# Reordering the router softmax, score transposes and top-k rounds inside the output-projection loop

A Trainium2 kernel in raw Bass, reviewed for correctness before it was run.

## The reference

~~~python
import math
import jax, jax.numpy as jnp
from jax import lax
import numpy as np
D_MODEL = 1024
BATCH = 1
SEQ = 1024
DEPTH = 1
DEC_BATCH = 1
DEC_SEQ = 256
PAST_LEN = 128
GRID_W = 64
D_MIX = D_MODEL
NA_HEADS = 8
NA_HEAD_DIM = D_MIX // 2 // NA_HEADS
NA_KH = 8
NA_KW = 16
DIFF_HEADS = 4
DIFF_HALF_DIM = D_MIX // 2 // DIFF_HEADS // 2
DIFF_V_DIM = 2 * DIFF_HALF_DIM
W_NA = NA_HEADS * NA_HEAD_DIM
W_DIFF = DIFF_HEADS * DIFF_V_DIM
D_IN = 3 * W_NA + 3 * W_DIFF
Q_BLOCK = 128
T5_BUCKETS = 32
T5_MAX_DIST = 128
N_EXPERTS = 16
CAPACITY_FACTOR = 2
D_EXPERT = 2816
EPS = 1e-6
kernel_name = 'hymba_na_diff_ec_encoder'
def rms_norm(x, w):
    xf = x.astype(jnp.float32)
    y = xf * lax.rsqrt(jnp.mean(xf * xf, axis=-1, keepdims=True) + EPS)
    return (y * w.astype(jnp.float32)).astype(x.dtype)
def t5_bucket(rel):
    nb = T5_BUCKETS // 2
    max_exact = nb // 2
    n = jnp.abs(rel)
    large = max_exact + (jnp.log(jnp.maximum(n, 1).astype(jnp.float32) / max_exact)
                         / math.log(T5_MAX_DIST / max_exact) * (nb - max_exact)).astype(jnp.int32)
    large = jnp.minimum(large, nb - 1)
    return jnp.where(rel > 0, nb, 0) + jnp.where(n < max_exact, n, large)
def neighbourhood_attention(q, k, v, rpb, norm_w):
    B, T = q.shape[0], q.shape[1]
    rows = T // GRID_W
    kh = min(NA_KH, rows)
    r = jnp.arange(rows)
    row_start = jnp.clip(r - kh // 2, 0, rows - kh)
    key_rows = row_start[:, None] + jnp.arange(kh)[None, :]
    c = jnp.arange(GRID_W)
    col_start = jnp.clip(c - NA_KW // 2, 0, GRID_W - NA_KW)
    in_win = (c[None, :] >= col_start[:, None]) & (c[None, :] < col_start[:, None] + NA_KW)
    dr = key_rows - r[:, None] + (NA_KH - 1)
    dc = jnp.clip(c[None, :] - c[:, None], -(NA_KW - 1), NA_KW - 1) + (NA_KW - 1)
    bias = rpb[:, dr[:, None, :, None], dc[None, :, None, :]].astype(jnp.float32)
    mask = in_win[:, None, :]
    scale = NA_HEAD_DIM ** -0.5
    def one_seq(args):
        qs, ks, vs = args
        qg = qs.reshape(rows, GRID_W, NA_HEADS, NA_HEAD_DIM)
        kg = ks.reshape(rows, GRID_W, NA_HEADS, NA_HEAD_DIM)[key_rows]
        vg = vs.reshape(rows, GRID_W, NA_HEADS, NA_HEAD_DIM)[key_rows]
        s = jnp.einsum('rqhd,rikhd->hrqik', qg, kg).astype(jnp.float32) * scale + bias
        s = jnp.where(mask, s, -jnp.inf)
        p = jax.nn.softmax(s.reshape(NA_HEADS, rows, GRID_W, kh * GRID_W), axis=-1)
        p = p.reshape(s.shape).astype(vs.dtype)
        o = jnp.einsum('hrqik,rikhd->rqhd', p, vg)
        return o.reshape(T, NA_HEADS, NA_HEAD_DIM)
    o = lax.map(one_seq, (q, k, v))
    o = rms_norm(o, norm_w)
    return o.reshape(B, T, W_NA)
def diff_attention(q, k, v, t5_table, lam_q1, lam_k1, lam_q2, lam_k2, subln_w, lambda_init):
    B, T = q.shape[0], q.shape[1]
    nblk = T // Q_BLOCK
    f32 = jnp.float32
    lam = (jnp.exp(jnp.sum(lam_q1.astype(f32) * lam_k1.astype(f32)))
           - jnp.exp(jnp.sum(lam_q2.astype(f32) * lam_k2.astype(f32))) + lambda_init)
    scale = DIFF_HALF_DIM ** -0.5
    k_pos = jnp.arange(T)
    qb = q.reshape(B, nblk, Q_BLOCK, DIFF_HEADS, 2, DIFF_HALF_DIM).transpose(1, 0, 2, 3, 4, 5)
    def one_block(args):
        q_blk, start = args
        q_pos = start + jnp.arange(Q_BLOCK)
        bias = t5_table[t5_bucket(k_pos[None, :] - q_pos[:, None])]
        bias = bias.transpose(2, 0, 1).astype(f32)[:, None]
        s = jnp.einsum('bqhcd,bkhcd->bhcqk', q_blk, k).astype(f32) * scale + bias
        p = jax.nn.softmax(s, axis=-1)
        a = (p[:, :, 0] - lam * p[:, :, 1]).astype(v.dtype)
        return jnp.einsum('bhqk,bkhe->bqhe', a, v)
    o = lax.map(one_block, (qb, jnp.arange(nblk) * Q_BLOCK))
    o = o.transpose(1, 0, 2, 3, 4).reshape(B, T, DIFF_HEADS, DIFF_V_DIM)
    o = rms_norm(o, subln_w) * (1.0 - lambda_init)
    return o.reshape(B, T, W_DIFF)
def expert_choice_ffn(h, w_router, w_gate, w_up, w_down):
    D = h.shape[-1]
    xt = h.reshape(-1, D)
    n = xt.shape[0]
    cap = CAPACITY_FACTOR * n // N_EXPERTS
    aff = jax.nn.softmax(jnp.einsum('nd,de->ne', xt, w_router).astype(jnp.float32), axis=-1)
    gates, idx = lax.top_k(aff.T, cap)
    def expert(args):
        idx_e, g_e, wg, wu, wd = args
        xe = xt[idx_e]
        he = jax.nn.silu(xe @ wg) * (xe @ wu)
        return (he @ wd) * g_e[:, None].astype(xt.dtype)
    ye = lax.map(expert, (idx, gates, w_gate, w_up, w_down))
    out = jnp.zeros_like(xt).at[idx.reshape(-1)].add(ye.reshape(-1, D))
    return out.reshape(h.shape)
def run_trunk(x, mix_norm_w, w_in, na_rpb, na_norm_w, t5_table, lambda_q1, lambda_k1,
              lambda_q2, lambda_k2, subln_w, w_out, ffn_norm_w, w_router, w_gate, w_up,
              w_down, final_norm_w):
    B, T = x.shape[0], x.shape[1]
    for l in range(DEPTH):
        lambda_init = 0.8 - 0.6 * math.exp(-0.3 * l)
        h = rms_norm(x, mix_norm_w[l])
        proj = jnp.einsum('btd,de->bte', h, w_in[l])
        qa, ka, va, qd, kd, vd = jnp.split(proj, 6, axis=-1)
        ya = neighbourhood_attention(
            qa.reshape(B, T, NA_HEADS, NA_HEAD_DIM), ka.reshape(B, T, NA_HEADS, NA_HEAD_DIM),
            va.reshape(B, T, NA_HEADS, NA_HEAD_DIM), na_rpb[l], na_norm_w[l])
        yb = diff_attention(
            qd.reshape(B, T, DIFF_HEADS, 2, DIFF_HALF_DIM), kd.reshape(B, T, DIFF_HEADS, 2, DIFF_HALF_DIM),
            vd.reshape(B, T, DIFF_HEADS, DIFF_V_DIM), t5_table, lambda_q1[l], lambda_k1[l],
            lambda_q2[l], lambda_k2[l], subln_w[l], lambda_init)
        x = x + jnp.einsum('bte,ed->btd', jnp.concatenate([ya, yb], axis=-1), w_out[l])
        x = x + expert_choice_ffn(rms_norm(x, ffn_norm_w[l]), w_router[l], w_gate[l], w_up[l], w_down[l])
    return rms_norm(x, final_norm_w)
def setup_inputs(seed: int = 0) -> dict:
    key = jax.random.key(seed)
    ks = jax.random.split(key, 20)
    f32 = jnp.float32
    nrm = lambda k, shape, s: (jax.random.normal(k, shape, f32) * s)
    return {
        'x_prompt': nrm(ks[0], (BATCH, SEQ, D_MODEL), 1.0),
        'x_sample': nrm(ks[1], (DEC_BATCH, DEC_SEQ, D_MODEL), 1.0),
        'mix_norm_w': 1.0 + nrm(ks[2], (DEPTH, D_MODEL), 0.02),
        'w_in': nrm(ks[3], (DEPTH, D_MODEL, D_IN), D_MODEL ** -0.5),
        'na_rpb': nrm(ks[4], (DEPTH, NA_HEADS, 2 * NA_KH - 1, 2 * NA_KW - 1), 0.2),
        'na_norm_w': 1.0 + nrm(ks[5], (DEPTH, NA_HEAD_DIM), 0.02),
        't5_table': nrm(ks[6], (T5_BUCKETS, DIFF_HEADS), 0.2),
        'lambda_q1': nrm(ks[7], (DEPTH, DIFF_HALF_DIM), 0.1),
        'lambda_k1': nrm(ks[8], (DEPTH, DIFF_HALF_DIM), 0.1),
        'lambda_q2': nrm(ks[9], (DEPTH, DIFF_HALF_DIM), 0.1),
        'lambda_k2': nrm(ks[10], (DEPTH, DIFF_HALF_DIM), 0.1),
        'subln_w': 1.0 + nrm(ks[11], (DEPTH, DIFF_V_DIM), 0.02),
        'w_out': nrm(ks[12], (DEPTH, D_MIX, D_MODEL), D_MIX ** -0.5),
        'ffn_norm_w': 1.0 + nrm(ks[13], (DEPTH, D_MODEL), 0.02),
        'w_router': nrm(ks[14], (DEPTH, D_MODEL, N_EXPERTS), D_MODEL ** -0.5),
        'w_gate': nrm(ks[15], (DEPTH, N_EXPERTS, D_MODEL, D_EXPERT), D_MODEL ** -0.5),
        'w_up': nrm(ks[16], (DEPTH, N_EXPERTS, D_MODEL, D_EXPERT), D_MODEL ** -0.5),
        'w_down': nrm(ks[17], (DEPTH, N_EXPERTS, D_EXPERT, D_MODEL), D_EXPERT ** -0.5),
        'final_norm_w': 1.0 + nrm(ks[18], (D_MODEL,), 0.02),
    }
def reference(x_prompt, x_sample, mix_norm_w, w_in, na_rpb, na_norm_w, t5_table, lambda_q1,
              lambda_k1, lambda_q2, lambda_k2, subln_w, w_out, ffn_norm_w, w_router, w_gate,
              w_up, w_down, final_norm_w):
    y_prompt = run_trunk(x_prompt, mix_norm_w, w_in, na_rpb, na_norm_w, t5_table, lambda_q1,
                         lambda_k1, lambda_q2, lambda_k2, subln_w, w_out, ffn_norm_w, w_router,
                         w_gate, w_up, w_down, final_norm_w)
    y_sample = run_trunk(x_sample, mix_norm_w, w_in, na_rpb, na_norm_w, t5_table, lambda_q1,
                         lambda_k1, lambda_q2, lambda_k2, subln_w, w_out, ffn_norm_w, w_router,
                         w_gate, w_up, w_down, final_norm_w)
    return (y_prompt, y_sample)
_drawn_inputs = setup_inputs
def setup_inputs(seed=0):
    import zlib
    import numpy as np
    out = dict(_drawn_inputs(seed))
    spreads = {}
    factors = {'na_norm_w': 3.61,
     'lambda_k1': 189.248,
     'lambda_q2': 6.619,
     'lambda_k2': 8.0,
     'subln_w': 5.106,
     'ffn_norm_w': 4.322,
     'final_norm_w': 24.401,
     'lambda_q1': 64.0}
    for name, (base, spread) in spreads.items():
        noise = np.random.default_rng([zlib.crc32(name.encode()), seed]).standard_normal(out[name].shape)
        drawn = base * np.exp(spread * noise) if base else spread * noise
        out[name] = __import__('jax').numpy.asarray(drawn.astype(out[name].dtype))
    for name, factor in factors.items():
        out[name] = (out[name] * factor).astype(out[name].dtype)
    return out
~~~

## The kernel before

This version passed the check below.

Parts that the change does not touch are left out, as marked.

~~~python
import math
import numpy as np
import concourse.bass as bass
from concourse import mybir
from concourse.alu_op_type import AluOpType as ALU
F32 = mybir.dt.float32
F32R = mybir.dt.float32r
BF16 = mybir.dt.bfloat16
U32 = mybir.dt.uint32
ACT = mybir.ActivationFunctionType
AX_X = mybir.AxisListType.X
P = 128
D = 1024
KT = D // P
NPR, NSA = 1024, 256
T = NPR + NSA
TT = T // P
TPR = NPR // P
GW = 64
NA_H, NA_D, NA_KH, NA_KW = 8, 64, 8, 16
NDR, NDC = 2 * NA_KH - 1, 2 * NA_KW - 1
DF_H, DF_V = 4, 128
JOBS = 4
NE, FF = 16, 2816
FT = FF // P
CP, CS = 2 * NPR // NE, 2 * NSA // NE
CT = CP + CS
EPS = 1e-6
SCALE = 0.125
LAMBDA_INIT = 0.8 - 0.6 * math.exp(0.0)
MASKED = -1e30
BIG = 3e38
JOBS8 = 2 * JOBS
NAS = JOBS * TT
STEPS = JOBS8 * TT
CHUNKS = 6
WO_STEP = (3, 6, 8)
LAST = STEPS - TT
GR = NPR // GW
OC = 8
def na_window(t):
    if t >= TPR:
        return TPR, NSA
    first, last = max(t - 1, 0), min(t + 1, TPR - 1)
    return first, (last - first + 1) * P
def na_blocks(t):
    return na_window(t)[1] // P
def row_start(r):
    return min(max(r - NA_KH // 2, 0), GR - NA_KH)
def df_keys(t):
    return (0, NPR) if t < TPR else (NPR, NSA)
# ... lines 52 to 64 left out
F_X = 0
F_TURN, F_OUT, F_WO = attention_fills()
def fill_end(s):
    return F_TURN[s] + -(-step_blocks(s) // 4)
CHUNK = [(1, 0, 512), (1, 512, 512), (1, NPR, NSA), (0, 0, 512), (0, 512, 512), (0, NPR, NSA)]
SHARE = [(0, 0, 4), (0, 4, 8), (1, 0, 4), (1, 4, 8), (2, 0, 8), (3, 0, 4), (3, 4, 8), (4, 0, 4), (4, 4, 8), (5, 0, 8)]
def qk_cols(j, i):
    return (0, 512)[i] + j * P if j < JOBS else 1536 + 512 * i + (j - JOBS) * P
UNIT = {}
UNIT_COLS = []
for _n, _c in ([((j, i), qk_cols(j, i)) for j in range(JOBS + 1) for i in (1, 0)]
               + [(("v", b), 2560 + b * P) for b in (0, 3, 1, 2)]
               + [((j, i), qk_cols(j, i)) for j in range(JOBS + 1, JOBS8) for i in (1, 0)]):
    UNIT[_n] = len(UNIT_COLS)
    UNIT_COLS.append(_c)
V_A, V_B = 0, 2 * TT
V_END = V_B + 2 * TT
NST = 4
NCV = 4
STW = 4096
CVW = 2048
PAIRS = FT // 2
def expert_loads():
    gu = [(w, 512 * b, min(512, FF - 512 * b)) for b in range(-(-FF // 512)) for w in "gu"]
    return gu + [("d", f, n) for n in range(2) for f in (0, 8, 16)]
def expert_pieces():
    gu = [(w, 2 * (b // 2) + (w == "u"), 256 * (b % 2), b) for b in range(PAIRS) for w in "gu"]
    first = 2 * -(-FF // 512)
    down = [("d", first + 3 * n + f // 8, f, min(4, FT - 2 - f) if f < 16 else 3)
            for n in range(2) for f in (0, 4, 8, 12, 16, 19)]
    return gu + down
LOADS, PIECES = expert_loads(), expert_pieces()
NLD, NPC, GU = len(LOADS), len(PIECES), 2 * PAIRS
HALF = (NPC - GU) // 2
PIECE_END = [max(k for k, p in enumerate(PIECES) if p[1] == ld) for ld in range(NLD)]
EVICTS = GU + KT
FIN_EARLY = (7, 8, 9)
FIN_GROUPS = ((7,), (8,), (9,), (0, 1), (2,), (3, 4), (5, 6))
FIN_ORDER = tuple(t for g in FIN_GROUPS for t in g)
SQUARES_AT = {14: (7,), 18: (8,), GU + 1: (9,), NPC - 6: (0, 1, 2), NPC - 5: (3, 4), NPC - 4: (5, 6)}
NORMS_AT = {GU + 2: (8,), GU + 3: (9,), NPC - 6: (0, 1), NPC - 5: (2,), NPC - 4: (3, 4), NPC - 3: (5, 6)}
LOWS_FIRST = (GU + 1, GU + 3, GU + 5, GU + HALF + 2, GU + HALF + 4)
PARTS = 5
EARLY_ROUNDS = {6: ((0, 2), (2, 6)), 7: ((6, 8), (8, 12)), 8: ((12, 14), (14, 16))}
def t5_runs():
    rel = np.arange(-(NPR - 1), NPR)
    n = np.abs(rel)
    large = 8 + (np.log(np.maximum(n, 1).astype(np.float32) / np.float32(8))
                 / np.float32(math.log(16)) * np.float32(8)).astype(np.int32)
    b = np.where(rel > 0, 16, 0) + np.where(n < 8, n, np.minimum(large, 15))
    cuts = [0] + [i for i in range(1, len(b)) if b[i] != b[i - 1]] + [len(b)]
    return [(a, z, int(b[a])) for a, z in zip(cuts, cuts[1:])]
class Own:
    def __init__(self, eng, sem):
        self.eng, self.sem, self.n, self.base = eng, sem, 0, 0
    def __call__(self, ins):
        ins.then_inc(self.sem, 1)
        self.n += 1
    def wait(self):
        self.eng.wait_ge(self.sem, self.base + self.n)
    def loop(self, i, per):
        self.start, self.per, self.base, self.n = self.n, per, i * per, self.n
    def end(self, turns):
        assert self.n - self.start == self.per, (self.n - self.start, self.per)
        self.n, self.base = self.start + turns * self.per, 0
def build(nc, x_prompt, x_sample, mix_norm_w, w_in, na_rpb, na_norm_w, t5_table, lambda_q1,
          lambda_k1, lambda_q2, lambda_k2, subln_w, w_out, ffn_norm_w, w_router, w_gate, w_up,
          w_down, final_norm_w, y_prompt, y_sample):
    xp, xs = x_prompt[0], x_sample[0]
    yp, ys = y_prompt[0], y_sample[0]
    win, wout, wr = w_in[0], w_out[0], w_router[0]
    wg, wu, wd = w_gate[0], w_up[0], w_down[0]
    G_d = nc.dram_tensor("bias_rows", (GW, NA_H * NDR, P + GW), F32).ap()
    F_d = nc.dram_tensor("t5_rows", (DF_H, 2 * NPR), F32).ap()
    W_d = nc.dram_tensor("t5_octets", (DF_H, OC, 2 * TPR - 1, 2 * GR - 1, OC), F32).ap()
    Fs_d = nc.dram_tensor("t5_shifted", (DF_H, P, NSA + 3 * P), F32).ap()
    y_d = nc.dram_tensor("mixed", (T, D), F32).ap()
    hn_d = nc.dram_tensor("ffn_in", (T, D), F32).ap()
    acc_d = nc.dram_tensor("residual", (T, D), F32).ap()
# ... lines 144 to 155 left out
    K = 1024
    BASE = (nc.sbuf_base + 63) // 64 * 64
# ... lines 158 to 172 left out
    V = at("V", [P, TT, 512], F32, 110 * K)
# ... lines 174 to 183 left out
    TB = [at(f"TB{b}", [P, 5, 2, P], F32, (150 + 8 * b) * K) for b in range(2)]
    TS = [at(f"TS{b}", [P, 2, 6, GW], F32, (155 + 8 * b) * K) for b in range(2)]
    TR = [at(f"TR{b}", [P, 2, GR, 3 * OC], F32, (166 + 3 * b) * K) for b in range(2)]
    BS = [at(f"BS{b}", [P, NSA + P], F32, 162 * K + 1536 * b) for b in range(2)]
    BT = [at("BT0", [P, 1920], F32, 166 * K), at("BT1", [P, 1920], F32, 150 * K)]
    E0 = 173 * K + 512
    En = at("En", [P, 4, 3 * P], F32, E0)
    E = at("E", [P, 4, 1024], F32, E0)
    A = at("A", [P, D], F32, 158 * K)
# ... lines 193 to 216 left out
    rsx = after("rsx", [P, 2 * TT], F32)
    nmax = after("nmax", [P, 2 * TT], F32)
    lsum = after("lsum", [P, 2, TT, 2], F32)
    sso = [after(f"sso{b}", [P, TT, 2], F32) for b in range(2)]
    ca = after("ca", [P, 2 * TT], F32)
    cb = after("cb", [P, 2 * TT], F32)
    rl1 = after("rl1", [P, TT], F32)
    cf = after("cf", [P, TT], F32)
    half = after("half", [P, 4 * TT], F32)
# ... lines 226 to 241 left out
    WK = at("WK", [80, 2, 2 * P], F32, 68 * K)
# ... lines 243 to 248 left out
    wrt = at("wrt", [P, KT, NE], F32, 76 * K)
    lg = at("lg", [P, 2, NE], F32, 76 * K + 512)
    eg = at("eg", [P, 2, NE], F32, 76 * K + 640)
    zer = at("zer", [P, NE], F32, 76 * K + 768)
    chosen = at("chosen", [P, 2, TT, NE], BF16, 77 * K)
    tri = at("tri", [P, P], BF16, 77 * K + 640)
# ... lines 255 to 259 left out
    place[0] = R0
    aff = after("aff", [P, TT, NE], F32)
    posm = after("posm", [P, TT, NE + 2], F32)
    NG = after("NG", [P, TT, NE + 2, 8], BF16)
# ... lines 264 to 277 left out
    X = at("X", [P, KT, 2 * CT], F32R, 85 * K)
# ... lines 279 to 301 left out
    S = nc.alloc_psum_tensor("S", [P, 2, 1024], F32)
    PT = nc.alloc_psum_tensor("PT", [P, 2, 512], F32)
    OG = nc.alloc_psum_tensor("OG", [P, 2, 512], F32)
    O, G = OG[:, 0, :], OG[:, 1, :]
# ... lines 306 to 314 left out
    def sem(name):
        return nc.alloc_semaphore(name)
# ... lines 317 to 348 left out
    ss2_ready, rs2_ready = sem("ss2_ready"), sem("rs2_ready")
    logits_ready, logits_neg, logits_exp = sem("logits_ready"), sem("logits_neg"), sem("logits_exp")
    aff_ready, affT_ready = sem("aff_ready"), sem("affT_ready")
    cutoff_ready = sem("cutoff_ready")
    aff_ps, cutoff_ps, chosen_ready, pos_ps = sem("aff_ps"), sem("cutoff_ps"), sem("chosen_ready"), sem("pos_ps")
# ... lines 354 to 380 left out
    def load_src(n):
        e, (w, a, b) = n // NLD, LOADS[n % NLD]
        if w == "d":
            rows = min(8, FT - a) * P
            return wd[e, a * P:a * P + rows, b * 512:(b + 1) * 512].rearrange("(f p) n -> p f n", p=P)
        return (wg if w == "g" else wu)[e, :, a:a + b].rearrange("(k p) f -> p k f", p=P)
    def load_dst(n):
        w, a, b = LOADS[n % NLD]
        if w == "d":
            return stg[:, n % NST, 0:min(8, FT - a) * 512].rearrange("p (f n) -> p f n", n=512)
        return stg[:, n % NST, 0:KT * b].rearrange("p (k f) -> p k f", f=b)
    def piece_load(g):
# ... lines 393 to 405 left out
    with nc.Block() as block:
# ... lines 407 to 551 left out
        def _(pe):
# ... lines 553 to 595 left out
            def scores(s):
# ... lines 597 to 605 left out
                else:
                    k0, nk = df_keys(t)
                    chunks = [(a, a, min(512, nk - a)) for a in range(0, nk, 512)]
                q = slice(t * P, (t + 1) * P)
                for at_, key, ln in chunks:
# ... lines 611 to 731 left out
                for k in range(KT):
                    if t == 0 and c == 0 and k % 2 == 0:
                        pe.wait_ge(wo_split, k // 2 + 1)
                    mm = three(S[:, t % 2, cols], yT_h[:, t % 2, k, :], yT_l[:, t % 2, k, :],
                               wo_h[:, k, cols], wo_l[:, k, cols], k == 0, k == KT - 1)
                if c == 1:
                    mm.then_inc(mixed_ready, 1)
            def router(t):
                pe.wait_ge(turned_copied, wo_fill["h", t] + 2)
                if t == 0:
                    pe.wait_ge(wrt_in, 32)
                    pe.wait_ge(out_read, STEPS)
                else:
                    pe.wait_ge(logits_neg, t)
                for k in range(KT):
                    mm = pe.matmul(G[:, 0:NE], h2T[:, k, :], wrt[:, k, :],
                                   start=(k == 0), stop=(k == KT - 1))
                mm.then_inc(logits_ready, 1)
            def aff_turn(t):
                pe.wait_ge(aff_ready, t + 1)
                if t >= 1:
                    pe.wait_ge(affT_ready, t)
                pe.transpose(O[0:NE, 256:256 + P], aff[:, t, :], identf[:, :]).then_inc(aff_ps, 1)
            y_turn(0)
            values(STEPS - 1)
            for t in range(TT + 2):
                if t < TT:
                    wo_half(t, 0)
                if 1 <= t <= TT:
                    pe.wait_ge(h2_ready, t)
                    for c in range(2):
                        turn(wo_fill["h", t - 1] + c, [h2t[:, b * P:(b + 1) * P] for b in range(4 * c, 4 * c + 4)])
                if t + 1 < TT:
                    y_turn(t + 1)
                if t < TT:
                    wo_half(t, 1)
                if 1 <= t <= TT:
                    router(t - 1)
                if t >= 2:
                    aff_turn(t - 2)
            pe.wait_ge(cutoff_ready, 1)
            pe.transpose(S[:, 0, 0:48], least[:, :], identf[0:48, 0:48]).then_inc(cutoff_ps, 1)
            pe.wait_ge(chosen_ready, 1)
            ranks = S[:, 1, 0:2 * TT * NE].rearrange("p (m t e) -> p m t e", m=2, t=TT)
            def count(out, mat, what, first=False, last=False):
                return pe.matmul(out, mat[:, :], what, start=first, stop=last, skip_group_check=True)
            count(S[:, 1, 0:2 * TT * NE], tri, chosen[:, :, :, :].rearrange("p m t e -> p (m t e)"), first=True)
            for t in range(TPR):
                if t + 1 < TPR:
                    n = TPR - t - 1
                    count(ranks[:, 0, t + 1:TPR, :], one, chosen[:, 0, t, :].unsqueeze(1).to_broadcast([P, n, NE]))
                    count(ranks[:, 1, t + 1:TPR, :], row_le, chosen[:, 1, t, :].unsqueeze(1).to_broadcast([P, n, NE]))
                if t:
                    count(ranks[:, 1, 0:t, :], row_lt, chosen[:, 1, t, :].unsqueeze(1).to_broadcast([P, t, NE]))
                count(ranks[:, 1, 0:TPR, :], one, chosen[:, 0, t, :].unsqueeze(1).to_broadcast([P, TPR, NE]))
            for t in range(TPR, TT):
                if t + 1 < TT:
                    count(ranks[:, :, t + 1:TT, :], one,
                          chosen[:, :, t, :].unsqueeze(2).to_broadcast([P, 2, TT - t - 1, NE]))
                mm = count(ranks[:, 1, TPR:TT, :], one,
                           chosen[:, 0, t, :].unsqueeze(1).to_broadcast([P, TT - TPR, NE]), last=t == TT - 1)
            mm.then_inc(pos_ps, 1)
            def index_list(n):
                pe.wait_ge(onehot_ready, n)
                if n >= 3:
                    pe.wait_ge(y_copied, 4 * (n - 2))
                for t in range(TPR):
                    pe.matmul(PT[:, 0, 0:PARTS], oh[:, t, :], NG[:, t, job(n - 1), 0:PARTS].rearrange("p a b -> p (a b)"),
                              start=(t == 0), stop=(t == TPR - 1))
                for t in range(2):
                    mm = pe.matmul(PT[:, 0, 8:8 + PARTS], ohs[:, t, :],
                                   NG[:, TPR + t, job(n - 1), 0:PARTS].rearrange("p a b -> p (a b)"),
                                   start=(t == 0), stop=(t == 1))
                mm.then_inc(idx_ps, 1)
# ... lines 806 to 946 left out
        def _(act):
# ... lines 948 to 1016 left out
            def exps(s, hf):
# ... lines 1018 to 1021 left out
                act.wait_ge(scores_read, 2 * s + hf + 1)
                act.activation(e, e, ACT.Exp, scale=-1.0, bias=nmax[:, col:col + 1],
                               accum_out=lsum[:, j % 2, t, hf:hf + 1]).then_inc(exp_done, 1)
            def turned_copy(s):
                if s:
                    act.wait_ge(out_ready, s)
                nb = step_blocks(s)
                for n in range(0, nb, 4):
                    m, f = min(4, nb - n), F_TURN[s] + n // 4
                    act.wait_ge(turned, f + 1)
                    act.activation(PTs[:, n:n + m, :], PT[:, f % 2, 0:m * P].rearrange("p (k n) -> p k n", n=P),
# ... lines 1033 to 1085 left out
            for s in range(LAST, STEPS):
                exps(s, 0)
                if s >= LAST + 2:
                    turned_copy(s - 2)
                if s <= LAST + 1:
                    df_out(s - 2)
                if s >= LAST + 3:
                    df_out(s - 3)
                exps(s, 1)
                if s == LAST:
                    turned_copy(s - 1)
                if s % TT in WO_STEP:
                    wo_round(WO_STEP.index(s % TT))
            turned_copy(STEPS - 2)
            df_out(STEPS - 3)
            turned_copy(STEPS - 1)
            df_out(STEPS - 2)
            def y_round(t):
                for c in range(2):
                    f = wo_fill["y", t] + c
                    act.wait_ge(turned, f + 1)
                    act.activation(yT_h[:, t % 2, 4 * c:4 * c + 4, :],
                                   PT[:, f % 2, :].rearrange("p (k n) -> p k n", k=4),
                                   ACT.Copy).then_inc(turned_hi, 1)
            y_round(0)
            df_out(STEPS - 1)
            wo_round(3)
            for t in range(TT + 2):
                if 1 <= t <= TT:
                    act.wait_ge(x2_ready, t)
                    if t >= 2:
                        act.wait_ge(ss2_ready, t - 1)
                    act.activation(sq2[:, :], x2t[:, :], ACT.Square,
                                   accum_out=ssx[:, TT + t - 1:TT + t]).then_inc(ss2_ready, 1)
                if t + 1 < TT:
                    y_round(t + 1)
                if t >= 2:
                    u = t - 2
                    act.wait_ge(logits_neg, u + 1)
                    act.activation(eg[:, u % 2, :], lg[:, u % 2, :], ACT.Exp, scale=-1.0,
                                   bias=nmax[:, u:u + 1], accum_out=lsum[:, 0, u, 0:1]).then_inc(logits_exp, 1)
                if t == TT:
                    act.wait_ge(logits_ready, TT - 1)
                    for c in range(2):
                        f = wo_fill["h", TT - 1] + c
                        act.wait_ge(turned, f + 1)
                        act.activation(h2T[:, 4 * c:4 * c + 4, :], PT[:, f % 2, :].rearrange("p (k n) -> p k n", k=4),
                                       ACT.Copy).then_inc(turned_copied, 1)
            def x_round(n, q, b):
                act.wait_ge(xturned, n)
                if q % 2 == 0:
                    act.activation(X[:, 2 * q:2 * q + 4, CP:CT],
                                   x_banks[b][:, 2 * CP:2 * CP + 4 * CS].rearrange("p (k n) -> p k n", k=4), ACT.Copy)
                act.activation(X[:, 2 * q:2 * q + 2, 0:CP],
                               x_banks[b][:, 0:2 * CP].rearrange("p (k n) -> p k n", k=2),
                               ACT.Copy).then_inc(x_hi, 1)
            def p_round(g):
                n = piece_load(g)
                act.wait_ge(stage_in[n % NST], 16 * (n // NST + 1))
                if g >= NCV:
                    act.wait_ge(pieces_done, g - NCV + 1)
                act.activation(piece_conv(wh, g), piece_stage(g), ACT.Copy).then_inc(rounded, 1)
            def y_copy(e, q):
                act.wait_ge(yturned, 4 * e + q + 1)
                if q == 0 and e:
                    act.wait_ge(scattered, 16 * e)
                    act.wait_ge(scattered_s, 32 * e)
                if q % 2:
                    act.activation(ysm[:, q // 2, :], PT[:, 1, 2 * CP:2 * CP + 4 * CS], ACT.Copy,
                                   scale=gate[:, e % 2, 1:2])
                act.activation(ye[:, 256 * q:256 * q + 256], PT[:, q % 2, 0:256], ACT.Copy,
                               scale=gate[:, e % 2, 0:1]).then_inc(y_copied, 1)
            def fin_square(t):
                n = FIN_ORDER.index(t)
                act.wait_ge(fin_in[t], 16)
                if n:
# ... lines 1162 to 1220 left out
        def _(dve):
# ... lines 1222 to 1253 left out
            def h_lows(t):
                for c in range(2):
                    f = F_X + 2 * t + c
                    dve.wait_ge(turned_hi, f + 1)
                    out = (slice(None), slice(4 * c, 4 * c + 4), slice(t * P, (t + 1) * P))
                    dve.tensor_tensor(hT_l[out], PT[:, f % 2, :].rearrange("p (k n) -> p k n", k=4),
                                      hT_h[out].bitcast(F32), ALU.subtract).then_inc(turned_copied, 1)
            def window_mask():
# ... lines 1262 to 1270 left out
                A, C = msk_w[:, 0, :], msk_w[:, 1, :]
                dve.tensor_scalar(msk_w[:, 2, :], A, -float(NA_KW // 2), None, ALU.is_ge)
                dve.tensor_scalar(msk_w[:, 3, :], C, float(GW - NA_KW), None, ALU.is_ge)
                dve.tensor_scalar(msk_w[:, 4, :], A, float(NA_KW // 2 - 1), None, ALU.is_le)
                own(dve.tensor_scalar(msk_w[:, 5, :], C, float(NA_KW - 1), None, ALU.is_le))
                own.wait()
                dve.tensor_tensor(msk_w[:, 6, :], msk_w[:, 2, :], msk_w[:, 3, :], ALU.max)
# ... lines 1278 to 1320 left out
            own.wait()
            own(dve.tensor_scalar(lam_s[:, 5:6], lam_s[:, 4:5], -LAMBDA_INIT, None, ALU.add))
            def proj_lows(j, c):
                i, t0, ln = CHUNK[c]
# ... lines 1325 to 1337 left out
            def bias_max(s, hf, src, bias, dst):
                col = 2 * (s % TT) + hf
                dve.tensor_tensor_reduce(dst, src, bias, -1.0, BIG, ALU.add, ALU.min,
                                         nmax[:, col:col + 1]).then_inc(scores_read, 1)
            def na_bias(s):
                j, t = s // TT, s % TT
# ... lines 1344 to 1386 left out
            def mix(s):
# ... lines 1388 to 1391 left out
                if s > LAST:
                    dve.wait_ge(turned, fill_end(s - 1))
                own(dve.reciprocal(rl1[:, t:t + 1], lsum[:, j % 2, t, 1:2]))
                own.wait()
                own(dve.tensor_scalar(cf[:, t:t + 1], rl1[:, t:t + 1], lsum[:, j % 2, t, 0:1], lam_s[:, 5:6],
                                      ALU.mult, ALU.mult))
                own.wait()
# ... lines 1399 to 1444 left out
            def y_lows(t):
                for c in range(2):
                    f = wo_fill["y", t] + c
                    dve.wait_ge(turned_hi, 2 * TT + 2 * t + c + 1)
                    out = (slice(None), t % 2, slice(4 * c, 4 * c + 4), slice(None))
                    dve.tensor_tensor(yT_l[out], PT[:, f % 2, :].rearrange("p (k n) -> p k n", k=4),
                                      yT_h[out].bitcast(F32), ALU.subtract).then_inc(turned_copied, 1)
            def affT_copy(t):
                dve.wait_ge(aff_ps, t + 1)
                row, part = 32 * (t // 2 % 2 if t < TPR else 2), t // 4 if t < TPR else 1
                dve.tensor_copy(WK[row:row + NE, part, t % 2 * P:(t % 2 + 1) * P],
                                O[0:NE, 256:256 + P]).then_inc(affT_ready, 1)
            def best_eight(part, rows, r0, r1):
                for r in range(r0, r1):
                    eight = ranked[0:rows, part, 8 * r:8 * r + 8]
# ... lines 1460 to 1463 left out
            def merge(part):
                a, b, out = merges[:, 0, :], merges[:, 1, :], merges[:, 2 + part, :]
                own(dve.tensor_copy(b, ranked[32:48, part, ::-1]))
                own.wait()
                own(dve.tensor_tensor(a, ranked[0:NE, part, :], b, ALU.max))
                own.wait()
                p, q = a, b
                for d in (64, 32, 16, 8, 4, 2, 1):
                    if d == 1:
                        q = out
                    low_, high_ = (x.rearrange("p (g h d) -> p g h d", h=2, d=d) for x in (p, q))
                    dve.tensor_tensor(high_[:, :, 0, :], low_[:, :, 0, :], low_[:, :, 1, :], ALU.max)
                    own(dve.tensor_tensor(high_[:, :, 1, :], low_[:, :, 0, :], low_[:, :, 1, :], ALU.min))
                    own.wait()
                    p, q = q, p
            y_lows(0)
            wo_lows(3)
            dve.wait_ge(wo_split, 3)
            own(dve.memset(WK[:, :, :], 0.0))
            own(dve.memset(least[:, :], 0.0))
            own(dve.memset(zer[:, :], 0.0))
            own.wait()
            for t in range(TT + 2):
                u = t - 1
                if 1 <= t <= TT:
                    dve.wait_ge(mixed_ready, t)
                    dve.wait_ge(xt_in[u % 2], 16 * (u // 2 + 1))
                    if u >= 1:
                        dve.wait_ge(x2_stored, 16 * u)
                        dve.wait_ge(h2_ready, u)
                    own(dve.tensor_tensor(x2t[:, :], S[:, u % 2, :], xt[:, u % 2, :], ALU.add))
                    own.wait()
                    dve.sem_inc(mixed_read, 1)
                    dve.sem_inc(x2_ready, 1)
                    if t in EARLY_ROUNDS:
                        dve.wait_ge(affT_ready, 4)
                        best_eight(0, 48, *EARLY_ROUNDS[t][0])
                    if t == TT:
                        dve.wait_ge(affT_ready, TPR)
                        best_eight(1, 48, 0, 2)
                    dve.wait_ge(rs2_ready, t)
                    if u == 0:
                        dve.wait_ge(wrt_in, 32)
                    if u >= 1:
                        dve.wait_ge(turned, wo_fill["h", u - 1] + 2)
                        dve.wait_ge(h2_stored, 16 * u)
                    dve.scalar_tensor_tensor(h2t[:, :], x2t[:, :], rsx[:, TT + u:TT + u + 1], fwb[:, :],
                                             ALU.mult, ALU.mult).then_inc(h2_ready, 1)
                    for c in range(2 if u < TT - 1 else 0):
                        f = wo_fill["h", u] + c
                        dve.wait_ge(turned, f + 1)
                        if u >= 1 and c == 0:
                            dve.wait_ge(logits_ready, u)
                        dve.tensor_copy(h2T[:, 4 * c:4 * c + 4, :],
                                        PT[:, f % 2, :].rearrange("p (k n) -> p k n", k=4)).then_inc(turned_copied, 1)
                if t + 1 < TT:
                    y_lows(t + 1)
                if t >= 2:
                    u = t - 2
                    dve.wait_ge(logits_ready, u + 1)
                    dve.tensor_tensor_reduce(lg[:, u % 2, :], G[:, 0:NE], zer[:, :],
                                             -1.0, BIG, ALU.add, ALU.min, nmax[:, u:u + 1]).then_inc(logits_neg, 1)
                    dve.wait_ge(logits_exp, u + 1)
                    own(dve.reciprocal(rl1[:, u:u + 1], lsum[:, 0, u, 0:1]))
                    own.wait()
                    dve.tensor_scalar(aff[:, u, :], eg[:, u % 2, :], rl1[:, u:u + 1], None,
                                      ALU.mult).then_inc(aff_ready, 1)
                if t in EARLY_ROUNDS:
                    best_eight(0, 48, *EARLY_ROUNDS[t][1])
                if t == TT - 1:
                    merge(0)
                if t == TT:
                    best_eight(1, 48, 2, 8)
                if t == TT + 1:
                    best_eight(1, 48, 8, 12)
                if t >= 2:
                    affT_copy(t - 2)
            dve.wait_ge(affT_ready, TT)
            best_eight(1, 80, 12, 16)
            dve.tensor_copy(least[32:48, :], ranked[64:80, 1, P - 1:P].to_broadcast([NE, P]))
            merge(1)
            own(dve.tensor_tensor(top2[:, :], merges[:, 2, :], merges[:, 3, ::-1], ALU.max))
            own.wait()
            own(dve.tensor_reduce(cutoff[:, :], top2[:, :], AX_X, ALU.min))
            own.wait()
            dve.tensor_copy(least[0:NE, :], cutoff[:, 0:1].to_broadcast([NE, P])).then_inc(cutoff_ready, 1)
            dve.wait_ge(cutoff_ps, 1)
            for t0, t1, e0 in ((0, TPR, 0), (TPR, TT, 32)):
                lim = S[:, 0, e0:e0 + NE].unsqueeze(1).to_broadcast([P, t1 - t0, NE])
                for m, op in enumerate((ALU.is_gt, ALU.is_equal)):
                    ins = dve.tensor_tensor(chosen[:, m, t0:t1, :], aff[:, t0:t1, :], lim, op)
            ins.then_inc(chosen_ready, 1)
            dve.wait_ge(pos_ps, 1)
            dve.wait_ge(ng_ready, 1)
            dve.wait_ge(chosen_ready, 1)
            own(dve.scalar_tensor_tensor(places[:, :, :, :], chosen[:, :, :, :], -10000.0,
                                         S[:, 1, 0:2 * TT * NE].rearrange("p (m t e) -> p m t e", m=2, t=TT),
                                         ALU.mult, ALU.add))
            own.wait()
            own(dve.tensor_tensor(posm[:, :, 0:NE], places[:, 0, :, :], places[:, 1, :, :], ALU.min))
            own.wait()
            def onehots(n):
                c = job(n - 1)
                if not isinstance(n, int) or n > 1:
                    dve.wait_ge(idx_ps, n - 1)
                dve.tensor_tensor(oh[:, :, :], iotaS[:, :].unsqueeze(1).to_broadcast([P, TPR, P]),
                                   posm[:, 0:TPR, c].to_broadcast([P, TPR, P]), ALU.is_equal)
                for t in range(2):
                    ins = dve.tensor_tensor(ohs[:, t, :].rearrange("p (c n) -> p c n", c=4),
                                            iotaS[:, 0:CS].unsqueeze(1).to_broadcast([P, 4, CS]),
                                            posm[:, TPR + t, c].unsqueeze(1).to_broadcast([P, 4, CS]), ALU.is_equal)
                ins.then_inc(onehot_ready, 1)
            def index_sum(n):
                c = (n - 1) % 2
                dve.wait_ge(idx_ps, n)
                if n >= 3:
                    dve.wait_ge(scattered, 16 * (n - 2))
                    dve.wait_ge(scattered_s, 32 * (n - 2))
                dve.tensor_scalar(idx[:, c, 0:1], PT[:, 0, 0:1], PT[:, 0, 1:2], None, ALU.add)
                dve.tensor_reduce(gate[:, c, 0:1], PT[:, 0, 2:PARTS], AX_X, ALU.add)
                if n == NE:
                    own(dve.tensor_scalar(token[0:CS, :], PT[0:CS, 0, 8:9], PT[0:CS, 0, 9:10], 1.0 / KT, ALU.add, ALU.mult))
                    own.wait()
                    dve.tensor_scalar(idx_acc[0:CS, :], token[0:CS, :], 0.0, None, ALU.add)
                    dve.tensor_scalar(idx_out[0:CS, :], token[0:CS, :], -float(NPR), None, ALU.add)
                for m in range(2):
                    dve.tensor_scalar(idx[:, c, 1 + m:2 + m], PT[:, 0, 8:9], PT[:, 0, 9:10], chunk[:, m:m + 1],
# ... lines 1591 to 1696 left out
        def _(pool):
# ... lines 1698 to 1736 left out
            own(pool.memset(TR[1][:, :, :, :], MASKED))
            own(pool.tensor_scalar(slw[:, :], slw[:, :], 1.0 - LAMBDA_INIT, None, ALU.mult))
            own.wait()
            pool.sem_inc(te_clear, 1)
# ... lines 1741 to 1755 left out
            def bias_tables(j):
# ... lines 1757 to 1761 left out
                own(pool.tensor_tensor(te, te, mask[:, :].unsqueeze(1).to_broadcast([P, 12, GW]), ALU.add))
                for b, u, side in ((0, 0, None), (1, 0, 0), (2, 1, None), (3, 2, 1), (4, 2, None)):
                    out = TB[j % 2][:, b, :, :].rearrange("p h (r c) -> p (h r) c", c=OC)
                    cols = tr[:, :, OC * u:OC * u + OC]
                    if side is None:
                        own(pool.tensor_copy(out, cols))
                    else:
# ... lines 1769 to 1772 left out
            def heads(j, wide, w, col, t0=0, t1=TT):
                n = (t1 - t0) * P // wide
                ls = lsum[:, j % 2, t0:t1, 0:P // wide]
                so = sso[j % 2][:, t0:t1, 0:P // wide]
                a = ca[:, 0:n].rearrange("p (t c) -> p t c", c=P // wide)
# ... lines 1778 to 1821 left out
            def list_constants():
# ... lines 1823 to 1836 left out
                own(pool.iota(NG[:, 0:TPR, :, 1], [[0, TPR], [0, NE + 2]], base=0, channel_multiplier=GW // OC,
                              allow_small_or_imprecise_dtypes=True))
                own(pool.tensor_scalar(less_col[:, :], col_of[:, :], -float(GW // OC), None, ALU.mult))
                own.wait()
                own(pool.tensor_scalar(NG[:, 0:TPR, :, 0], NG[:, 0:TPR, :, 0], col_of[:, 0:1], None, ALU.add))
                own(pool.tensor_scalar(NG[:, 0:TPR, :, 1], NG[:, 0:TPR, :, 1], less_col[:, 0:1], None, ALU.add))
                own.wait()
                own(pool.iota(NG[:, TPR:TT, :, 0], [[KT * P, TT - TPR], [0, NE + 2]], base=KT * NPR, channel_multiplier=0,
# ... lines 1845 to 1860 left out
            def gate_parts(t0, t1):
                a, rest = aff[:, t0:t1, :], g_rest[:, t0:t1, :]
                own(pool.tensor_copy(NG[:, t0:t1, 0:NE, 2], a))
                own.wait()
# ... lines 1865 to 1884 left out
            for t0, t1 in ((0, TPR), (TPR, TT)):
                pool.wait_ge(aff_ready, t1)
                stand()
                gate_parts(t0, t1)
            pool.wait_ge(h2_stored, 16 * TT)
            pool.wait_ge(x2_stored, 16 * TT)
            def gather(n):
                pool.wait_ge(idx_ready, n)
                stand()
                c = (n - 1) % 2
                pool.indirect_dma_start(xe[:, :], None, hn_d,
                                        bass.IndirectOffsetOnAxis(ap=idx[:, c, 0:1], axis=0)).then_inc(gathered, 16)
                for m in range(2):
                    pool.indirect_dma_start(xsm[:, m, :], None, hn_chunks,
                                            bass.IndirectOffsetOnAxis(ap=idx[:, c, 1 + m:2 + m], axis=0)
                                            ).then_inc(gathered_s, 16)
            def last_rows():
# ... lines 1902 to 1904 left out
                c = (NE - 1) % 2
                pool.indirect_dma_start(xe[:, :], None, acc_d,
                                        bass.IndirectOffsetOnAxis(ap=idx[:, c, 0:1], axis=0)).then_inc(last_in, 16)
                pool.indirect_dma_start(xes[:, :], None, acc_d,
                                        bass.IndirectOffsetOnAxis(ap=idx_acc[0:CS, 0:1], axis=0)).then_inc(last_in, 16)
            def x_bf16(n, q):
# ... lines 1911 to 1918 left out
            def scatter(e):
# ... lines 1920 to 1923 left out
                stand()
                pool.indirect_dma_start(acc_d, bass.IndirectOffsetOnAxis(ap=idx[:, e % 2, 0:1], axis=0), ye[:, :], None,
                                        compute_op=ALU.add).then_inc(scattered, 16)
                for m in range(2):
                    pool.indirect_dma_start(acc_chunks, bass.IndirectOffsetOnAxis(ap=idx[:, e % 2, 1 + m:2 + m], axis=0),
                                            ysm[:, m, :], None, compute_op=ALU.add).then_inc(scattered_s, 16)
            def fin_scale(g):
                tiles = FIN_GROUPS[g]
# ... lines 1932 to 1968 left out
            pool.indirect_dma_start(yp, bass.IndirectOffsetOnAxis(ap=idx[:, (NE - 1) % 2, 0:1], axis=0), xe[:, :],
                                    None).then_inc(rows_out, 16)
            pool.wait_ge(fin_out_s, 16 * (TT - TPR))
            pool.wait_ge(rows_done_s, 1)
            stand()
            pool.indirect_dma_start(ys, bass.IndirectOffsetOnAxis(ap=idx_out[0:CS, 0:1], axis=0), xes[:, :],
                                    None).then_inc(rows_out_s, 16)
_INS = ['x_prompt', 'x_sample', 'mix_norm_w', 'w_in', 'na_rpb', 'na_norm_w', 't5_table', 'lambda_q1',
        'lambda_k1', 'lambda_q2', 'lambda_k2', 'subln_w', 'w_out', 'ffn_norm_w', 'w_router', 'w_gate',
        'w_up', 'w_down', 'final_norm_w']
_OUTS = [((1, NPR, D), 'float32'), ((1, NSA, D), 'float32')]
def kernel(**inputs):
# ... lines 1981 to 1986 left out
    for name in _INS:
        a = _np.ascontiguousarray(inputs[name])
        arrays[f"in_{name}_dram"] = a
        args.append(nc.dram_tensor(f"in_{name}_dram", a.shape, _mybir.dt.from_np(a.dtype), kind="ExternalInput").ap())
    for i, (shape, dtype) in enumerate(_OUTS):
        dt = _mybir.dt.from_np(_np.dtype(dtype))
        args.append(nc.dram_tensor(f"out_{i}_dram", shape, dt, kind="ExternalOutput").ap())
# ... lines 1994 to 1998 left out
~~~

## The change

The change shortens the router's path through the loop that does the output projection, the residual add and the FFN norm. The Vector engine now does the softmax of token tile t-2 right after the residual add. The Scalar engine does its Exp before rounding the next `y` tile, and the Tensor engine transposes the affinities before the second `wo_half`. The scores therefore reach `WK` earlier in each trip, so the best-eight rounds start one trip sooner. They are spread over more trips through `ROUNDS_AHEAD` and `ROUNDS_BEHIND`, with the first merge moved from trip 9 to trip 8.

~~~diff
--- before.py
+++ after.py
@@ -104,9 +104,10 @@
 SQUARES_AT = {14: (7,), 18: (8,), GU + 1: (9,), NPC - 6: (0, 1, 2), NPC - 5: (3, 4), NPC - 4: (5, 6)}
 NORMS_AT = {GU + 2: (8,), GU + 3: (9,), NPC - 6: (0, 1), NPC - 5: (2,), NPC - 4: (3, 4), NPC - 3: (5, 6)}
 LOWS_FIRST = (GU + 1, GU + 3, GU + 5, GU + HALF + 2, GU + HALF + 4)
 PARTS = 5
-EARLY_ROUNDS = {6: ((0, 2), (2, 6)), 7: ((6, 8), (8, 12)), 8: ((12, 14), (14, 16))}
+ROUNDS_AHEAD = {6: (0, 5, 6), 7: (0, 11, 12), 10: (1, 5, 6)}
+ROUNDS_BEHIND = {5: (0, 0, 5), 6: (0, 6, 11), 7: (0, 12, 16), 9: (1, 0, 5), 10: (1, 6, 11), 11: (1, 11, 12)}
 def t5_runs():
     rel = np.arange(-(NPR - 1), NPR)
     n = np.abs(rel)
     large = 8 + (np.log(np.maximum(n, 1).astype(np.float32) / np.float32(8))
@@ -762,14 +763,14 @@
                     for c in range(2):
                         turn(wo_fill["h", t - 1] + c, [h2t[:, b * P:(b + 1) * P] for b in range(4 * c, 4 * c + 4)])
                 if t + 1 < TT:
                     y_turn(t + 1)
+                if t >= 2:
+                    aff_turn(t - 2)
                 if t < TT:
                     wo_half(t, 1)
                 if 1 <= t <= TT:
                     router(t - 1)
-                if t >= 2:
-                    aff_turn(t - 2)
             pe.wait_ge(cutoff_ready, 1)
             pe.transpose(S[:, 0, 0:48], least[:, :], identf[0:48, 0:48]).then_inc(cutoff_ps, 1)
             pe.wait_ge(chosen_ready, 1)
             ranks = S[:, 1, 0:2 * TT * NE].rearrange("p (m t e) -> p m t e", m=2, t=TT)
@@ -1116,15 +1117,15 @@
                     if t >= 2:
                         act.wait_ge(ss2_ready, t - 1)
                     act.activation(sq2[:, :], x2t[:, :], ACT.Square,
                                    accum_out=ssx[:, TT + t - 1:TT + t]).then_inc(ss2_ready, 1)
-                if t + 1 < TT:
-                    y_round(t + 1)
                 if t >= 2:
                     u = t - 2
                     act.wait_ge(logits_neg, u + 1)
                     act.activation(eg[:, u % 2, :], lg[:, u % 2, :], ACT.Exp, scale=-1.0,
                                    bias=nmax[:, u:u + 1], accum_out=lsum[:, 0, u, 0:1]).then_inc(logits_exp, 1)
+                if t + 1 < TT:
+                    y_round(t + 1)
                 if t == TT:
                     act.wait_ge(logits_ready, TT - 1)
                     for c in range(2):
                         f = wo_fill["h", TT - 1] + c
@@ -1494,14 +1495,21 @@
                     own(dve.tensor_tensor(x2t[:, :], S[:, u % 2, :], xt[:, u % 2, :], ALU.add))
                     own.wait()
                     dve.sem_inc(mixed_read, 1)
                     dve.sem_inc(x2_ready, 1)
-                    if t in EARLY_ROUNDS:
-                        dve.wait_ge(affT_ready, 4)
-                        best_eight(0, 48, *EARLY_ROUNDS[t][0])
-                    if t == TT:
-                        dve.wait_ge(affT_ready, TPR)
-                        best_eight(1, 48, 0, 2)
+                if t >= 2:
+                    v = t - 2
+                    dve.wait_ge(logits_ready, v + 1)
+                    dve.tensor_tensor_reduce(lg[:, v % 2, :], G[:, 0:NE], zer[:, :],
+                                             -1.0, BIG, ALU.add, ALU.min, nmax[:, v:v + 1]).then_inc(logits_neg, 1)
+                    dve.wait_ge(logits_exp, v + 1)
+                    own(dve.reciprocal(rl1[:, v:v + 1], lsum[:, 0, v, 0:1]))
+                    own.wait()
+                    dve.tensor_scalar(aff[:, v, :], eg[:, v % 2, :], rl1[:, v:v + 1], None,
+                                      ALU.mult).then_inc(aff_ready, 1)
+                if t in ROUNDS_AHEAD:
+                    best_eight(ROUNDS_AHEAD[t][0], 48, *ROUNDS_AHEAD[t][1:])
+                if 1 <= t <= TT:
                     dve.wait_ge(rs2_ready, t)
                     if u == 0:
                         dve.wait_ge(wrt_in, 32)
                     if u >= 1:
@@ -1517,27 +1525,16 @@
                         dve.tensor_copy(h2T[:, 4 * c:4 * c + 4, :],
                                         PT[:, f % 2, :].rearrange("p (k n) -> p k n", k=4)).then_inc(turned_copied, 1)
                 if t + 1 < TT:
                     y_lows(t + 1)
-                if t >= 2:
-                    u = t - 2
-                    dve.wait_ge(logits_ready, u + 1)
-                    dve.tensor_tensor_reduce(lg[:, u % 2, :], G[:, 0:NE], zer[:, :],
-                                             -1.0, BIG, ALU.add, ALU.min, nmax[:, u:u + 1]).then_inc(logits_neg, 1)
-                    dve.wait_ge(logits_exp, u + 1)
-                    own(dve.reciprocal(rl1[:, u:u + 1], lsum[:, 0, u, 0:1]))
-                    own.wait()
-                    dve.tensor_scalar(aff[:, u, :], eg[:, u % 2, :], rl1[:, u:u + 1], None,
-                                      ALU.mult).then_inc(aff_ready, 1)
-                if t in EARLY_ROUNDS:
-                    best_eight(0, 48, *EARLY_ROUNDS[t][1])
-                if t == TT - 1:
+                if 2 <= t < TT:
+                    affT_copy(t - 2)
+                if t in ROUNDS_BEHIND:
+                    dve.wait_ge(affT_ready, 4 if t < 8 else TPR)
+                    best_eight(ROUNDS_BEHIND[t][0], 48, *ROUNDS_BEHIND[t][1:])
+                if t == 8:
                     merge(0)
-                if t == TT:
-                    best_eight(1, 48, 2, 8)
-                if t == TT + 1:
-                    best_eight(1, 48, 8, 12)
-                if t >= 2:
+                if t >= TT:
                     affT_copy(t - 2)
             dve.wait_ge(affT_ready, TT)
             best_eight(1, 80, 12, 16)
             dve.tensor_copy(least[32:48, :], ranked[64:80, 1, P - 1:P].to_broadcast([NE, P]))
~~~

## The check

The check is the build for the chip, then a run in the instruction-level simulator with its race detector on. The run must end, and the outputs must be finite and agree with the reference within bounds. The ways it can end:

A. it passes
B. a data race: two accesses to the same memory (SBUF, PSUM or DRAM) that nothing orders, a PSUM bank conflict among them
C. a semaphore race: a wait that different increments can meet, or an increment or clear that is not ordered with a wait and can change what the wait sees
D. deadlock or hang: instructions wait on each other for ever, whether the build finds the cycle, the simulator stops, or the run times out
E. NaN or inf turns up in an output or on the way
F. wrong values: finite, but they differ from the reference by more than the check allows
G. a read of memory that was never written or still holds another tile's data, or an access out of bounds
H. the build refuses the kernel: no space, an operand or instruction that the hardware rules do not allow, or a check of the builder such as low-precision accumulation
I. the chip stops the program with an error

## The review, before the run

Constants: TT=10, TPR=8, and the loop runs t=0..11 on PE, ACT and DVE.

**Deadlock, the largest risk.** In trip t, DVE now needs two more things before it raises `h2_ready` to t.
- `logits_ready` ≥ t-1 comes from `router(t-2)`, at the end of PE trip t-1. That router needs the `h2T` copies and `logits_neg` ≥ t-2, both from DVE trip t-1.
- `logits_exp` ≥ t-1 comes from ACT trip t. ACT needs `x2_ready` ≥ t, raised just before, and `logits_neg` ≥ t-1, raised by the reduce just before. The Exp no longer stands behind `y_round(t+1)`, which depends on `h2_ready` t through PE's order of turns. Without the ACT move this would be a cycle; with it there is none.

PE's `aff_turn(t-2)` now stands before `wo_half(t, 1)`.
- It needs `aff_ready` ≥ t-1, which DVE raises before `h2_ready` t, already awaited by PE for t ≤ 10.
- It needs `affT_ready` ≥ t-2, from `affT_copy(t-3)` in DVE trip t-1.

DVE's `affT_copy(t-2)` waits for `aff_ps` ≥ t-1. On PE, where t+1 < TT, `y_turn(t+1)` comes right before that transpose, and DVE's `y_lows(t+1)` has already required it.

**Tail trips.**
- At t=10, `aff_turn(8)` needs `affT_ready` 8, from `affT_copy(7)` in DVE trip 9. `router(9)` needs ACT's last `h2T` copy, which follows Exp(8), and Exp(8) needs `logits_neg` 9 from DVE trip 10.
- At t=11, `router(9)`, reduce, Exp, multiply, `aff_turn(9)` and `affT_copy(9)` form a chain. `affT_ready` 9 comes from the end of DVE trip 10. All waits are met.

**Rounds.**
- Part 0 runs 0-5 (t=5), 5-6 and 6-11 (t=6), 11-12 and 12-16 (t=7): sixteen in order. `merge(0)` at t=8 follows.
- Part 1 runs 0-5 (t=9), 5-6 and 6-11 (t=10), 11-12 (t=11), then 12-16 after the loop with 80 rows.
- Part 0 needs tiles 0..3; `affT_copy(3)` runs in trip 5 just before `wait_ge(affT_ready, 4)`.
- Part 1 needs tiles 4..7; `affT_copy(7)` runs in trip 9 before the wait for TPR.
- The AHEAD rounds have no wait of their own, but each follows a BEHIND wait on the same part.
- Tiles 8 and 9 go to rows 64..79, outside the 48-row rounds.

**Buffers.**
- `lg[v%2]`: Exp(v-2) finished, since DVE waited for its `logits_exp`.
- `eg[v%2]`: multiply(v-2) is ordered through `aff_ready`, PE's transpose, `aff_ps` and `affT_copy(v-2)`, all before reduce(v).
- `G`: `router` waits for `logits_neg`.
- `O[0:NE, 256:384]`: ordered by `aff_ps` and `affT_ready`. Its first write still follows `router(0)` and its `out_read` wait.
- `O` and `G` are different PSUM banks. The Trainium skill's PSUM page makes bank by quadrant the collision unit, so the overlap of `affT_copy` with `router` is harmless.
- `x2t` has `own.wait()` before every reader. This is needed because `x2_ready` is raised by `dve.sem_inc`, a sequencer instruction, which by the skill's PSUM page does not wait for the add to complete.
- `yT_h` slots: ACT still passes `x2_ready` t, which implies `wo_half(t-1, 1)` finished, before `y_round(t+1)`.
- `PT` banks: guarded by `turned`, `turned_hi` and `turned_copied`, whose order of increments is unchanged.

**Variables.** `v = t - 2` keeps `u = t - 1` intact for the later `h2t` block. Arithmetic and shapes are unchanged.

**Least trust.** `logits_neg`, `logits_exp` and `aff_ready` now imply less than before: no `h2_ready` t, no `y_lows(t+1)`. An unseen user relying on that implication, or a `merges` buffer sharing bytes with something live until trip 9, would break. The visible waiters (PE, ACT, DVE, Pool's `gate_parts`) need only the named data. `WK` and its neighbours are already in use inside this loop.

A 93%, B 2.5%, C 0.5%, D 2%, E 0.3%, F 1%, G 0.3%, H 0.3%, I 0.1%.

Forecast: A

## The result

The version passed the check. It also gave the right result on a Trainium2 chip.

## Which parts matter

Each of these was run through the same check:

- the change without its part at lines 766 to 766 (from `if t < TT:`) of the kernel before: deadlocked ("DeadlockException: Deadlock detected! / simulate(): machine quiescent with 8 timeline(s) still parked — deadlock: /   core 0 I-27493: parked on SemWait { wait: SyncWait { sync_type: semaphore, id: 172, ant_name: Some("x2_ready"), wait_mode: sem_ge_imm, wait_value: Some(3), wait_reg: None }, receive_overhead_ns: 4 }")

## Why

The version passed the check and was right on a Trainium2 chip. PE, ACT and DVE each run the loop for t = 0 to 11.

**The new early wait on DVE.** In trip t, DVE first raises `x2_ready`. It then runs the reduce of tile t-2, stands at `dve.wait_ge(logits_exp, v + 1)`, and only later raises `h2_ready`. ACT's Exp needs `act.wait_ge(x2_ready, t)` and `act.wait_ge(logits_neg, u + 1)`, both raised above DVE's stand. The Exp now stands before `y_round(t + 1)`, so it waits for nothing later.

The slip here would be to leave ACT in its old order. In trip 2, ACT would stand in `y_round(3)`. That needs PE's `y_turn(3)`, which stands behind `pe.wait_ge(h2_ready, t)` with t = 2. DVE raises `h2_ready` to 2 only after its wait for `logits_exp` 1, and ACT's Exp would stand behind `y_round(3)`. That is a cycle by the printed lines; not run.

**The transpose of the affinities.** PE runs `aff_turn(t - 2)` after `y_turn(t + 1)`. It waits for `aff_ready` t-1, which DVE raises before `h2_ready` t (at t = 11, where there is no `h2_ready`, still before its own `affT_copy(9)`), and for `affT_ready` t-2, from `affT_copy(t - 3)` in DVE trip t-1. DVE's `affT_copy(t - 2)` comes near the end of its trip t, so PE's transpose does not depend on anything after it.

The run with a part left out concerns this call. Line 766 of the kernel before is where the call is inserted, and the deletion of the old call at the end of the trip is a separate place. The natural reading is that no call of `aff_turn` was left. Nothing printed other than that call raises `aff_ps`. In trip 2 DVE passes `y_lows(3)` and then stands in `affT_copy(0)` at `dve.wait_ge(aff_ps, t + 1)`, for 1. It never reaches `dve.sem_inc(x2_ready, 1)` of trip 3. ACT, having finished trip 2, stands at `act.wait_ge(x2_ready, t)` for 3. The tool text names `x2_ready` and `wait_value: Some(3)`, which fits; it prints one of 8 parked timelines and does not name its engine.

So that run shows the call is needed, not that its new place is. With the call at its old place after `router(t - 1)`, a trace of the printed lines finds no cycle: the router's inputs come before `affT_copy` on DVE. Not run.

**The rounds.** Part 0 runs 0–5, 5–6, 6–11, 11–12 and 12–16, and `merge(0)` follows in trip 8. Part 1 runs 0–5, 5–6, 6–11, 11–12 and then 12–16 after the loop. Tile 3 is copied in trip 5 and tile 7 in trip 9, each just before `dve.wait_ge(affT_ready, 4 if t < 8 else TPR)`. The rounds of `ROUNDS_AHEAD` have no wait, but a round of the same part has passed one in an earlier trip. Starting part 0 in trip 4 with that wait would hang DVE, which itself raises `affT_ready` to 4 only in trip 5; without the wait it would rank without tile 3. Not run.

**Reused buffers.** From `router(1)` on, `router` overwrites `G` only after `pe.wait_ge(logits_neg, t)`. The slot of `O` is rewritten only after `affT_ready`. `eg[:, v % 2, :]` is rewritten two tiles later, after `aff_ready`, `aff_ps` and `affT_copy` have passed. `v` keeps `u` whole for the `h2t` lines that follow.

**Not settled by reading.** Where `ranked` and `merges` lie, most of the body of `best_eight`, and the engine that raises `rs2_ready` are left out; only the pass speaks for them. No run shows whether the new order is faster.

## On a chip

The chip gave the right result, so little is left open for these inputs; further chip runs and other inputs are not shown. One risk a simulator pass could leave is timing between engines or between back-to-back Vector instructions. The Trainium skill's VectorE page says the drain after a Vector instruction does not make a same-engine read after a write safe, and names a semaphore among the remedies; the moved softmax has one in `own.wait()` after the reciprocal.

## The review in hindsight

The forecast was right. The deciding step was to ask, for each wait DVE meets before `h2_ready`, who raises it and what stands in front of that on the other engine. It found that the Exp "no longer stands behind `y_round(t+1)`" and named the cycle that the ACT move avoids.

The review also named the wait that the run with the call left out breaks: "DVE's `affT_copy(t-2)` waits for `aff_ps` ≥ t-1." It did not say that this call of `aff_turn` is the only visible source of `aff_ps`. The version under review kept that call, so nothing turned on it.

The count of rounds, the trips in which tiles 3 and 7 are copied and the check that the AHEAD rounds follow a BEHIND wait all agree with the printed lines. The doubts under "Least trust" rest on lines left out, and the pass answers them for this run.

## What to carry to other kernels

When a wait is moved earlier in a loop with several engines, list what the raiser of that semaphore must pass first, in its own code order, follow each of those waits through the other engines, and check that none of them leads back to something after the moved wait on the waiter's side. When a call that raises a semaphore is moved, check that exactly one call remains: with the insertion left out, the run stopped with a park on `x2_ready`, which is not the semaphore that the call raises. The name in a deadlock message is where an engine stands, so walk back from it to the engine that should raise it.
